# A change to a kernel

A Trainium2 kernel in raw Bass. Each change is traced through the code before it is run; then its result is given, and at the end why.

## The inputs

From the reference program:

~~~python
D_MODEL = 1024
BATCH = 1
SEQ = 512
DEPTH = 2
N_HEADS = 16
N_KV_HEADS = 2
HEAD_DIM = 64
GROUP = N_HEADS // N_KV_HEADS
ROT_DIM = HEAD_DIM // 4
ROPE_THETA = 500000.0
WINDOW = 128
BLOCK = 128
CONV_CH = D_MODEL // 2
CONV_WIDTH = 31
D_FF = -(-(8 * D_MODEL) // (3 * 256)) * 256
EPS = 1e-6
Q_W = N_HEADS * HEAD_DIM
KV_W = N_KV_HEADS * HEAD_DIM
IN_W = Q_W + 2 * KV_W + 2 * CONV_CH + 2 * D_MODEL
SPLITS = tuple(int(s) for s in np.cumsum([Q_W, KV_W, KV_W, CONV_CH, CONV_CH, D_MODEL])[:])
DEPTH_2 = 1
CHUNK = 128
RET_HEADS = 4
RET_DK = 128
RET_DV = 256
RET_QK_W = RET_HEADS * RET_DK
RET_V_W = RET_HEADS * RET_DV
SGU_GROUPS = 4
SGU_W = 1024
SGU_GW = SGU_W // SGU_GROUPS
D_FF_2 = 2816
CONV_W = 3
ROPE_BASE = 10000.0
IN_SPLITS = (RET_QK_W, RET_QK_W, RET_V_W, RET_V_W, SGU_W, SGU_W, D_MODEL, D_MODEL)
IN_W_2 = sum(IN_SPLITS)
_drawn_inputs = setup_inputs
def setup_inputs(seed=0):
    out = dict(first_inputs(seed))
    for name, value in second_inputs(seed + 1).items():
        if name != "x":
            out[name + "_2"] = value
    return out
def setup_inputs(seed=0):
    import zlib
    import numpy as np
    out = dict(_drawn_inputs(seed))
    spreads = {}
    factors = {'norm_mix': 3.009,
     'q_norm': 8.0,
     'k_norm': 8.0,
     'sinks': 18.089,
     'conv_ln_g': 3.41,
     'conv_ln_b': 3.681,
     'sgu_ln_b_2': 20.338,
     'b_spatial_2': 19.359,
     'conv_b_2': 4.06,
     'sgu_ln_g_2': 5.611,
     'g_post_mix_2': 3.79,
     'g_pre_ffn_2': 3.029,
     'g_post_ffn_2': 4.334}
    for name, (base, spread) in spreads.items():
        noise = np.random.default_rng([zlib.crc32(name.encode()), seed]).standard_normal(out[name].shape)
        drawn = base * np.exp(spread * noise) if base else spread * noise
        out[name] = __import__('jax').numpy.asarray(drawn.astype(out[name].dtype))
    for name, factor in factors.items():
        out[name] = (out[name] * factor).astype(out[name].dtype)
    return out
~~~

## The kernel

This version passes the check below. Parts that the changes do not touch are left out, as marked.

~~~python
from contextlib import ExitStack, contextmanager
import concourse.bass as bass
from concourse import mybir
import numpy as np
ALU = mybir.AluOpType
ACT = mybir.ActivationFunctionType
F32 = mybir.dt.float32
F32R = mybir.dt.float32r
P = 128
D = 1024
T = 512
KT = D // P
# ... lines 13 to 20 left out
FT = FF // P
# ... lines 22 to 26 left out
CH = 2048
# ... lines 28 to 42 left out
KEPT = 12
# ... lines 44 to 47 left out
N_CHUNKS = DEPTH * L_CHUNKS + S_CHUNKS
# ... lines 49 to 59 left out
    def count(self, sem):
        if sem.name not in self.counts:
            self.counts[sem.name] = Count(self.eng, sem)
        return self.counts[sem.name]
# ... lines 64 to 82 left out
        self.eng, self.sem, self.base, self.n = eng, sem, 0, 0
    def up(self, by=1):
        self.n += by
        return by
    def skip(self, by=1):
        self.n += by
    def next(self, by=1):
        self.n += by
        return self.base + self.n
    def now(self, back=0):
        return self.base + (self.n - back)
def program(nc, W, X, CONST, PARL, PARS, ROPE1, ROPE2, SGT, DIST, GOUT, OUT, strides):
    with ExitStack() as ctx:
# ... lines 96 to 103 left out
        raw = sb("w_raw", [P, 2, CH])
# ... lines 105 to 112 left out
        rstd = sb("rstd", [P, T])
# ... lines 114 to 116 left out
        tA = sb("tA", [P, T + 2])
        tB = sb("tB", [P, T + 2])
        tC = sb("tC", [P, T])
# ... lines 120 to 135 left out
        _, _, w3 = phase(("act_hi__", [P, FT, T], F32), ("act__", [P, FT - 2, T], F32), ("w_third_sum", [P, 2, CH // 4], F32))
# ... lines 137 to 180 left out
        def sem(name):
            return ctx.enter_context(nc.semaphore(name))
        s_x0 = sem("first_tile_loaded")
        s_xk = [sem("second_tile_loaded"), sem("third_tile_loaded"), sem("fourth_tile_loaded"),
                sem("two_tiles_loaded"), sem("x_loaded")]
        s_more = sem("first_more_loaded")
        s_rest = sem("first_rest_loaded")
        s_cst = sem("constants_loaded")
        s_par = sem("params_loaded")
# ... lines 190 to 195 stand in the diff
        s_half = sem("half_done")
        s_mmf = sem("tile_taken")
        s_ms = sem("misc_ready")
        s_msf = sem("misc_taken")
        s_fn = sem("scalar_value")
        s_val = sem("vector_value")
# ... lines 202 to 234 left out
        s_ao = sem("scalar_own")
        s_do = sem("vector_own")
# ... lines 237 to 252 left out
        s_so = sem("weight_operand_ready")
        s_ds = sem("weight_sum_by_vector")
# ... lines 255 to 257 left out
        s_sm = sem("strassen_product_ready")
        s_sc = sem("product_copied")
        s_sv = sem("product_taken")
# ... lines 261 to 287 left out
        OP = CH // 4
        A12, A22, A21, A11 = (slice(i * OP, (i + 1) * OP) for i in range(4))
# ... lines 290 to 315 left out
        def _(e):
            L = Loops(e, "sp", strides)
            w_free, raw_q, k_in, k_turned = (L.count(s) for s in (s_w, s_qr, s_kr, s_kt))
            operands = L.count(s_so)
            def load_free(n, slot, read, cols=CH):
                e.wait_ge(s_so, read)
                e.dma_start(raw[:, slot, 0:cols],
                            W[bass.ds(n, 1), :, 0:cols].rearrange("a p c -> (a p) c")).then_inc(s_raw[slot], 16)
# ... lines 324 to 326 left out
            def swap_halves(dst, src, told):
                for to, at in ((slice(0, DK // 2), slice(DK // 2, DK)), (slice(DK // 2, DK), slice(0, DK // 2))):
                    e.dma_start(dst[to, :], src[at, :]).then_inc(told, 16)
            def load(n, slot, cols=CH):
                e.wait_ge(s_w, w_free.next())
                e.dma_start(raw[:, slot, 0:cols],
                            W[bass.ds(n, 1), :, 0:cols].rearrange("a p c -> (a p) c")).then_inc(s_raw[slot], 16)
# ... lines 334 to 337 left out
            def first_weights(cs, landed):
                e.dma_start(raw[:, 0, cs], W[0:1, :, cs].rearrange("a p c -> (a p) c")).then_inc(landed, 16)
            def x_tiles(a, b, landed):
                e.dma_start(x[:, a:b, :], X[a:b].rearrange("k p t -> p k t")).then_inc(landed, 16)
# ... lines 342 to 347 left out
            first_weights(slice(CH // 2, CH), s_rest)
# ... lines 349 to 351 left out
            with L.loop(0, DEPTH) as l:
# ... lines 353 to 355 left out
                e.dma_start(parl[:], PARL[bass.ds(l, 1)].rearrange("a p c -> (a p) c")).then_inc(s_par, 16)
# ... lines 357 to 371 left out
                for c in range(QT):
                    e.wait_ge(s_qr, raw_q.next())
                    swap_pairs(swapped1, ssum[:])
                    load(n + (9 + c), (c + 1) % 2)
                load(n + (9 + QT), 1)
# ... lines 377 to 390 stand in the diff
                        pair_weights(n + (gate_up + 4) + i * 2 + c, c, operands.now(-1), operands.now(-3))
                        operands.skip(5)
                load_free(n + (L_CHUNKS - L_DOWN), 0, operands.now(-1), HALF)
                operands.skip(5)
                load_free(n + (L_CHUNKS - L_DOWN + 1), 1, operands.now(-1), HALF)
                operands.skip(2)
# ... lines 397 to 417 left out
            for hd in range(RH):
                for i, (to, src, told) in enumerate(((rqx, tA, s_sw), (ssum, tB, s_sk))):
                    e.wait_ge(s_mmf, DEPTH * L_MM + 8 + 8 + 8 + 16 + 2 + 4 * hd + i + 1)
                    swap_halves(to[:], src[:, 0:T], told)
# ... lines 422 to 431 left out
            for j in range(2 * TB):
                b, cs = j // 2, slice(j % 2 * T, j % 2 * T + T)
                e.wait_ge(s_fin, j + 1)
                e.dma_start(OUT[:, b, cs], zr[:, b, cs]).then_inc(s_out, 16)
            e.wait_ge(s_out, 16 * 2 * TB)
        @block.gpsimd
        def _(e):
            L = Loops(e, "pool", strides)
            sq_in, added, zeroed = L.count(s_sq), L.count(s_sum), L.count(s_zs)
            zero, own = L.count(s_zero), L.count(s_po)
# ... lines 442 to 452 stand in the diff
                e.dma_start(w3[:, a, :], W[n:n + 1, :, A11].rearrange("a p c -> (a p) c"),
                            accum_op=ALU.add).then_inc(s_a3[a], 16)
            def add_squares():
                e.wait_ge(s_zs, zeroed.next())
                for k in range(KT - 1):
# ... lines 458 to 463 left out
            def q_scale():
# ... lines 465 to 473 left out
                e.tensor_tensor(r, r, t, ALU.mult).then_inc(s_qn, scale.up())
            e.memset(tD[:], 0.0).then_inc(s_po, own.up())
            e.memset(tC[:, 0:P], 1.0).then_inc(s_po, own.up())
            e.memset(tC[:, P:2 * P], 0.0).then_inc(s_po, own.up())
            e.wait_ge(s_po, own.now())
            for kv, r in enumerate(kv_rows):
                e.memset(tC[r, P + kv * HD:P + kv * HD + HD], 1.0).then_inc(s_po, own.up())
# ... lines 481 to 483 left out
            for l in range(0, DEPTH):
# ... lines 485 to 489 left out
                for r in raws:
# ... lines 491 to 495 left out
                for r in raws:
                    r.skip(16 * (L_DOWN // 2))
                add_squares()
        @block.scalar
        def _(e):
# ... lines 501 to 506 stand in the diff
            root, gel, par, r2 = L.count(s_rs), L.count(s_gel), L.count(s_par), L.count(s_r2)
            high, sums = L.count(s_sh), L.count(s_ds)
            done, copies = L.count(s_sm), L.count(s_sc)
            thirds = [L.count(s_a3[0]), L.count(s_a3[1])]
            firsts = [L.count(s_a1[0]), L.count(s_a1[1])]
# ... lines 512 to 516 left out
            misc_taken.skip(1)
            def prep(slot, cols=CH, after_half=False):
                e.wait_ge(s_raw[slot], raws[slot].next(16))
# ... lines 520 to 523 left out
                e.activation(whi[:, slot, 0:cols], raw[:, slot, 0:cols], ACT.Copy).then_inc(s_whi, whi_out.up())
            def prep_out(c):
                e.wait_ge(s_raw[c % 2], raws[c % 2].next(16))
                e.wait_ge(s_mm, tiles.now())
                e.activation(wo[:, c, 0, :], raw[:, c % 2, :], ACT.Copy).then_inc(s_whi, whi_out.up())
            def prep_part(cs):
                e.activation(whi[:, 0, cs], raw[:, 0, cs], ACT.Copy).then_inc(s_whi, whi_out.up())
            def prep_rest():
                prep_part(slice(CH // 2, CH))
            def inverse_root(src, dst, signal=None):
                e.activation(src, src, ACT.Ln).then_inc(s_ao, own.up())
                e.wait_ge(s_ao, own.now())
                told = signal or fn
                e.activation(dst, src, ACT.Exp, scale=-0.5).then_inc(told.sem, told.up())
            def hi(dst, src, scale=1.0):
                e.activation(dst, src, ACT.Copy, scale=scale).then_inc(s_fn, fn.up())
# ... lines 540 to 544 left out
            def head_root():
                e.wait_ge(s_msf, misc_taken.next())
                e.activation(ks, kt, ACT.Ln).then_inc(s_ao, own.up())
                e.wait_ge(s_ao, own.now())
                e.activation(kr, ks, ACT.Exp, scale=-0.5).then_inc(s_ao, own.up())
                e.wait_ge(s_ao, own.now())
                e.activation(ks, kr, ACT.Square).then_inc(s_r2, r2.up())
            def up_gate(slot, cols=CH):
                tiles.skip(2)
                prep(slot, cols)
                e.wait_ge(s_mmf, taken.next(2))
                e.activation(tC[:], tB[:, 0:T], ACT.Sigmoid).then_inc(s_fn, fn.up())
            def exps(s, h):
                e.wait_ge(s_m, mxs.next())
                head = 2 * s + h
                hs = slice(4 * h, 4 * h + 4)
                e.activation(es[:, hs], ng[:, hs], ACT.Exp, bias=parl[:, A_SINK + head:A_SINK + head + 1])
                for n in range(TB):
# ... lines 563 to 565 left out
                    last = e.activation(p, p, ACT.Exp, bias=ng[:, j:j + 1], accum_out=ls[:, j:j + 1])
# ... lines 567 to 576 left out
            def raw_query():
                e.wait_ge(s_mm, tiles.next())
                e.activation(sq[:, 0, :], mm[0][:], ACT.Square).then_inc(s_sqq, sqq.up())
                e.activation(ssum[:], mm[0][:], ACT.Copy, scale=parl[:, A_QN:A_QN + 1]).then_inc(s_qr, raw_q.up())
            def scale_guess():
                e.wait_ge(s_hm, means.next())
                e.activation(qs[:, 1, :], qs[:, 0, :], ACT.Ln).then_inc(s_ao, own.up())
                e.wait_ge(s_ao, own.now())
                e.activation(qs[:, 1, :], qs[:, 1, :], ACT.Exp, scale=-0.5).then_inc(s_qx, guess.up())
# ... lines 586 to 592 left out
            for cs, told in ((slice(0, CH // 4), s_raw[0]), (slice(CH // 4, CH // 2), s_more)):
                e.dma_start(raw[:, 0, cs], W[0:1, :, cs].rearrange("a p c -> (a p) c")).then_inc(told, 16)
            e.preload_act_table_set(LN_EXP)
            e.wait_ge(s_po, 5)
            e.activation(onr[:, :, :], tC[:, 0:2 * P].rearrange("p (a b) -> p a b", a=2), ACT.Copy).then_inc(s_one, 1)
# ... lines 598 to 620 left out
            for l in range(0, DEPTH):
                e.preload_act_table_set(LN_EXP)
                e.wait_ge(s_msf, misc_taken.next())
                e.activation(rstd[:], ems, ACT.Ln).then_inc(s_ao, own.up())
                e.wait_ge(s_ao, own.now())
                e.activation(rstd[:], rstd[:], ACT.Exp, scale=-0.5).then_inc(s_fn, fn.up())
# ... lines 627 to 631 left out
                e.activation(sq[:, 1, :], pr[:, 0, 0:2, :].rearrange("p a b -> p (a b)"),
                             ACT.Square).then_inc(s_ao, own.up())
                e.wait_ge(s_ao, own.now())
# ... lines 635 to 690 left out
                misc_taken.skip(1)
                for t, dst in enumerate((tA[:, 0:T], tC[:], tD[:], sq[:, 0, :])):
# ... lines 693 to 696 left out
                e.wait_ge(s_msf, misc_taken.next())
                inverse_root(tB[:, 0:T], rstd_c)
                for t in range(CT):
                    e.wait_ge(s_val, val.next())
                    silu = e.activation(y[:, t, :], y[:, t, :], ACT.Silu, scale=parl[:, A_LG + t:A_LG + t + 1],
# ... lines 702 to 704 left out
                    else:
                        silu.then_inc(s_ao, own.up())
                        e.wait_ge(s_ao, own.now())
# ... lines 708 to 719 left out
                        prep(m // 4)
                def high_of(n, src):
                    e.activation(spot(whi, n), src, ACT.Copy).then_inc(s_sh, high.up())
                def copied_out(dst, src, product):
                    e.wait_ge(s_sm, done.now(-product))
# ... lines 725 to 730 stand in the diff
                    e.wait_ge(s_ds, sums.next())
                    e.activation(first_and_second_sum(whi), raw[:, p % 2, 2 * OP:CH], ACT.Copy).then_inc(s_sh, high.up())
                def other_highs(p):
                    e.activation(twelve_and_twenty_two(whi, p),
                                 raw[:, p % 2, 0:2 * OP].rearrange("p (b c) -> p b c", b=2),
                                 ACT.Copy).then_inc(s_sh, high.up())
                def third_high(p):
                    e.wait_ge(s_a3[p % 2], thirds[p % 2].next(16))
                    high_of(4, w3[:, p % 2, :])
# ... lines 740 to 742 left out
                def squared(m, d):
                    e.wait_ge(s_sum, added.next())
                    square(x[:, m, :], d)
                e.preload_act_table_set(LN_EXP)
                e.wait_ge(s_val, val.next())
                for k in range(HK):
# ... lines 749 to 754 left out
                    squared(k, 0)
# ... lines 756 to 760 left out
                    else:
                        landed(0)
                        e.wait_ge(s_mm, tiles.now())
                        high_of(0, raw[:, 0, A11])
# ... lines 765 to 771 left out
                    squared(HK + k, 1)
                    if k == 2:
                        e.wait_ge(s_ds, sums.next())
                        high_of(1, raw[:, 0, A21])
                        high_of(2, tA[:, 0:T])
                        high_of(3, raw[:, 0, A12])
# ... lines 778 to 780 left out
                high_of(6, raw[:, 0, A22])
# ... lines 782 to 787 left out
                e.wait_ge(s_ds, sums.next())
                high_of(5, tC[:])
                copied_out(copy_2[0], bank_x[0], 3)
                token_high(B22, k, x[:, KT - 1, second_half], g)
                copied_out(copy_5[0], bank_z[0], 2)
# ... lines 793 to 827 stand in the diff
                    e.wait_ge(s_val, val.next())
                    hi(tile(acth, m), tile(actf, m))
                def silu():
                    e.wait_ge(s_val, val.next())
                    e.activation(tC[:], tA[:, 0:T], ACT.Silu).then_inc(s_fn, fn.up())
                def gated_pair(p, m, split):
                    last = p == FT - 1
                    e.wait_ge(s_ds, sums.next())
                    e.wait_ge(s_sm, done.now(1))
                    high_of(5, raw[:, p % 2, A12])
# ... lines 838 to 844 stand in the diff
                    copied_out(copy_5[p % 2], bank_z[p % 2], 1)
                    copied_out(copy_2[p % 2], bank_x[p % 2], 3)
                    if not last:
# ... lines 848 to 853 stand in the diff
                        act_high(m)
                for p in range(2, FT):
                    gated_pair(p, p - 1, p > KEPT)
                def prep_down(slot, product):
                    landed(slot)
                    e.wait_ge(s_sm, done.now(-product))
                    e.activation(whi[:, slot, 0:HALF], raw[:, slot, 0:HALF], ACT.Copy).then_inc(s_whi, whi_out.up())
# ... lines 861 to 863 left out
                e.wait_ge(s_sm, done.now(-4))
# ... lines 865 to 870 left out
                done.skip(7)
# ... lines 872 to 892 left out
            for i in range(2):
                prep(0, after_half=True)
                if i == 0:
                    e.wait_ge(s_msf, misc_taken.next())
                    inverse_root(tD[:], rstd[:], signal=root)
# ... lines 898 to 906 left out
            inverse_root(mv[:, :, 1:2], mv[:, :, 1:2])
# ... lines 908 to 927 left out
            e.activation(sm[:, 1, :], sm[:, 0, :], ACT.Exp, scale=-1.0).then_inc(s_fn, fn.up())
# ... lines 929 to 933 left out
            def decay_table(hd):
                e.wait_ge(s_val, val.next())
                e.activation(dtab[:, hd, :], dtab[:, hd, :], ACT.Exp).then_inc(s_fn, fn.up())
# ... lines 937 to 945 left out
            def head_squares():
                for d in range(2):
                    e.wait_ge(s_val, val.next())
                    e.activation(sq[:, d, :], (tC, tD)[d][:], ACT.Square).then_inc(s_fn, fn.up())
                e.wait_ge(s_val, val.next())
                hi(sumh[:], sq[:, 0, :])
            def output_root():
                e.preload_act_table_set(LN_EXP)
                e.wait_ge(s_msf, misc_taken.next())
# ... lines 955 to 1025 left out
            def root_half(hs):
                e.wait_ge(s_msf, misc_taken.next())
# ... lines 1028 to 1055 left out
            e.wait_ge(s_msf, misc_taken.next())
# ... lines 1057 to 1060 left out
            def gelu():
                taken.skip(2)
                e.wait_ge(s_val, val.next())
                e.activation(tC[:], tC[:], ACT.Gelu_apprx_tanh).then_inc(s_fn, fn.up())
# ... lines 1065 to 1097 left out
        def _(e):
            L = Loops(e, "dve", strides)
            whi_in, w_out, tiles, taken = L.count(s_whi), L.count(s_w), L.count(s_mm), L.count(s_mmf)
            misc, misc_taken, fn, val = L.count(s_ms), L.count(s_msf), L.count(s_fn), L.count(s_val)
# ... lines 1102 to 1105 left out
            raw_q, sums, means, scale, dens = (L.count(s) for s in (s_qr, s_hs, s_hm, s_qn, s_rl))
# ... lines 1107 to 1109 left out
            highs, operands, wsums = L.count(s_sh), L.count(s_so), L.count(s_ds)
            done, copies, products = L.count(s_sm), L.count(s_sc), L.count(s_sv)
# ... lines 1112 to 1115 left out
            e.sem_inc(s_sv, 8)
# ... lines 1117 to 1119 left out
            e.sem_inc(s_msf, 1)
# ... lines 1121 to 1137 left out
            def take(dst, bank, op_in=None):
                e.wait_ge(s_mm, tiles.next())
                TT(dst, four[bank], rstd[:] if op_in is None else op_in, ALU.mult).then_inc(s_mmf, taken.up())
# ... lines 1141 to 1148 left out
            def lo(dst, src, hi_, out=None):
                e.wait_ge(s_fn, fn.next())
                told = out or sub
# ... lines 1152 to 1212 left out
            for l in range(0, DEPTH):
# ... lines 1214 to 1249 left out
                def newton():
                    e.wait_ge(s_r2, r2.next())
                    e.wait_ge(s_msf, misc_taken.now())
# ... lines 1253 to 1278 left out
                TS(kt, kt, 1.0 / HD, None, ALU.mult).then_inc(s_msf, misc_taken.up())
# ... lines 1280 to 1304 left out
                for c in range(QT):
# ... lines 1306 to 1323 left out
                    e.wait_ge(s_hs, sums.next())
# ... lines 1325 to 1329 left out
                    TT(tC[:], swapped1, rope1[:, 1, :], ALU.mult).then_inc(s_do, own.up())
                    e.wait_ge(s_mmf, taken.now())
                    e.wait_ge(s_do, own.now())
                    TT(qr[:, c % 2, :], tB[:, 0:T], tC[:], ALU.add).then_inc(s_q, qo.up())
# ... lines 1334 to 1347 left out
                TT(tC[:], y[:, 0, :], y[:, 1, :], ALU.add).then_inc(s_do, own.up())
# ... lines 1349 to 1355 left out
                TT(tC[:], tC[:], y[:, 2, :], ALU.add).then_inc(s_do, own.up())
                convolve(TAPS_B[5])
                e.wait_ge(s_do, own.now())
                TT(tC[:], tC[:], y[:, 3, :], ALU.add).then_inc(s_rot, rot.up())
# ... lines 1360 to 1362 left out
                TS(tB[:, 0:T], mi[:], 1.0 / CONV_CH, None, ALU.mult).then_inc(s_msf, misc_taken.up())
                e.wait_ge(s_msf, misc_taken.now())
# ... lines 1365 to 1371 left out
                TT(tA[:, 0:T], tA[:, 0:T], sq[:, 0, :], ALU.add).then_inc(s_rot, rot.up())
# ... lines 1373 to 1409 left out
                def low_of(n, src):
                    e.wait_ge(s_sh, highs.next())
                    TT(spot(wlo, n), src, r32(spot(whi, n)), ALU.subtract).then_inc(s_so, operands.up())
# ... lines 1413 to 1415 left out
                def new_x_by_halves(m, d):
                    e.wait_ge(s_mm, tiles.next())
                    for h, told in ((second_half, val), (first_half, taken)):
                        TT(x[:, m, h], mm[d][:, h], x[:, m, h], ALU.add).then_inc(told.sem, told.up())
# ... lines 1420 to 1438 left out
                def second_sum(p):
                    a = p % 2
                    e.wait_ge(s_a1[a], firsts[a].next(16))
                    e.wait_ge(s_so, operands.now(1))
                    TT(raw[:, a, A11], raw[:, a, A11], raw[:, a, A21], ALU.add).then_inc(s_ds, wsums.up())
# ... lines 1444 to 1450 left out
                def first_lows(p):
                    e.wait_ge(s_sh, highs.next())
                    TT(first_and_second_sum(wlo), raw[:, p % 2, 2 * OP:CH], r32(first_and_second_sum(whi)),
                       ALU.subtract).then_inc(s_so, operands.up())
                def other_lows(p):
                    e.wait_ge(s_sh, highs.next())
                    TT(twelve_and_twenty_two(wlo, p), raw[:, p % 2, 0:2 * OP].rearrange("p (b c) -> p b c", b=2),
                       r32(twelve_and_twenty_two(whi, p)), ALU.subtract).then_inc(s_so, operands.up())
                def fourth_sum(p, second):
                    a = p % 2
                    e.wait_ge(s_so, operands.now())
                    TT(raw[:, a, A12], raw[:, a, A12], second, ALU.add).then_inc(s_ds, wsums.up())
                def gate_sum(p, product):
                    e.wait_ge(s_sm, done.now(-product))
                    e.wait_ge(s_sc, copies.now(-3))
                    halves = lambda t: t.rearrange("p (h c) -> p h c", h=2)
                    TT(halves(tA[:, 0:T]), banks_yz[p % 2], halves(copies_12[p % 2]), ALU.add).then_inc(s_sv, products.up())
                    copies.skip(3)
                def gate_scaled():
                    TT(tA[:, 0:T], tA[:, 0:T], rstd[:], ALU.mult).then_inc(s_val, val.up())
                def gate_takes(p, product):
                    gate_sum(p, product)
                    e.wait_ge(s_sv, products.now())
                    gate_scaled()
                def act_of(p, m, product, told, silu):
                    e.wait_ge(s_fn, silu)
                    e.wait_ge(s_sm, done.now(-product))
                    TT(tile(actf, m, 0, TH), bank_x[p % 2], tC[:, 0:TH], ALU.mult).then_inc(s_sv, products.up())
                    TT(tile(actf, m, TH, T), tB[:, 0:TH], tC[:, TH:T], ALU.mult).then_inc(told.sem, told.up())
                def act_low(m):
                    lo(tile(actl, m), tile(actf, m), tile(acth, m))
                def up_takes(p, product, copy):
                    e.wait_ge(s_sm, done.now(-product))
                    e.wait_ge(s_sc, copies.now(-copy))
                    TT(tB[:, 0:TH], bank_x[p % 2], copy_5[p % 2], ALU.add).then_inc(s_sv, products.up())
                TS(minus_g, parl[:, A_GF:A_GF + KT], -1.0, None, ALU.mult).then_inc(s_val, val.up())
                e.wait_ge(s_val, val.now())
                for k in range(HK - 1):
# ... lines 1489 to 1493 left out
                    if k == 2:
                        e.wait_ge(s_a1[0], firsts[0].next(16))
                        TT(tA[:, 0:T], raw[:, 0, A11], raw[:, 0, A21], ALU.add).then_inc(s_ds, wsums.up())
                        e.wait_ge(s_ds, wsums.now())
                        TT(tC[:], raw[:, 0, A12], tA[:, 0:T], ALU.add).then_inc(s_ds, wsums.up())
# ... lines 1499 to 1509 left out
                low_of(0, raw[:, 0, A11])
                low_of(1, raw[:, 0, A21])
                low_of(2, tA[:, 0:T])
                new_x(k, 0)
                difference(k)
                low_of(3, raw[:, 0, A12])
# ... lines 1516 to 1521 left out
                low_of(6, raw[:, 0, A22])
                sum_token_low(T3, k)
                low_of(4, w3[:, 0, :])
                low_of(5, tC[:])
                token_low(B22, k, x[:, KT - 1, second_half], g)
                sum_token_low(T4, k)
                low_of(0, raw[:, 1, A11])
                low_of(1, raw[:, 1, A21])
                up_takes(0, 5, 3)
# ... lines 1531 to 1556 stand in the diff
                    low_of(5, raw[:, p % 2, A12])
                    low_of(0, raw[:, (p + 1) % 2, A11])
                    silu = fn.next()
                    low_of(4, w3[:, p % 2, :])
                    second_sum(p + 1)
                    act_of(p - 1, m, 2, val if split else own, silu)
# ... lines 1563 to 1566 left out
                    fourth_sum(p + 1, raw[:, (p + 1) % 2, A11])
                    up_takes(p, 5, 2)
                    done.skip(7)
# ... lines 1570 to 1574 left out
                low_of(5, raw[:, 1, A12])
                silu = fn.next()
                low_of(4, w3[:, 1, :])
                act_of(FT - 2, FT - 2, 2, val, silu)
                act_low(FT - 2)
                up_takes(FT - 1, 5, 2)
# ... lines 1581 to 1589 left out
                done.skip(7)
# ... lines 1591 to 1594 left out
                def down(m, d, cols=HALF):
# ... lines 1596 to 1601 left out
                    scaled = (tA, tB)[d][:, 0:T]
                    TT(scaled, mm[d][:], rstd[:], ALU.mult).then_inc(s_mmf, taken.up())
# ... lines 1604 to 1654 left out
            for c in range(KT // 2):
# ... lines 1656 to 1658 left out
                TT(tD[:], tA[:, 0:T], us[:, ct, :], ALU.mult).then_inc(s_val, val.up())
# ... lines 1660 to 1709 left out
            def turn_a(dst, src, scale):
                e.wait_ge(s_mmf, taken.now())
                STT(dst[:], src[:, 0:T], scale, rope2[:, 0, :], ALU.mult, ALU.mult).then_inc(s_do, own.up())
            def turn_b(dst, src, swap, landed, scale, dst_hi, dst_lo):
                e.wait_ge(landed.sem, landed.next(32))
                STT(src[:, 0:T], swap[:], scale, rope2[:, 1, :], ALU.mult, ALU.mult).then_inc(s_do, own.up())
# ... lines 1716 to 1718 left out
            def output_variance():
                e.wait_ge(s_ms, misc.next())
                TS(sq[:, 0, :], mi[:], 1.0 / DV, EPS * DV * DV, ALU.mult, ALU.add).then_inc(s_msf, misc_taken.up())
# ... lines 1722 to 1729 left out
            for hd in range(RH):
# ... lines 1731 to 1771 left out
                e.tensor_copy(tC[:], ob[:]).then_inc(s_val, val.up())
# ... lines 1773 to 1798 left out
            for m in range(KT):
                take(tA[:, 0:T], m % 2, ar[:, m, :])
                e.wait_ge(s_mmf, taken.now())
                TT(tD[:], tA[:, 0:T], msgu[:, m, :], ALU.add).then_inc(s_val, val.up())
# ... lines 1803 to 1808 left out
            for cs, told, by in ((slice(0, CH // 2), s_oh, 1), (slice(CH // 2, CH), s_w, w_out.up())):
                TT(wo[:, 1, 1, cs], raw[:, 1, cs], r32(wo[:, 1, 0, cs]), ALU.subtract).then_inc(told, by)
# ... lines 1811 to 1819 left out
            def half_norm(hs):
                e.wait_ge(s_ms, misc.next())
                TS(tD[:, hs], mi[:, hs], 1.0 / D, EPS, ALU.mult, ALU.add).then_inc(s_msf, misc_taken.up())
# ... lines 1823 to 1874 left out
            def take_up(src, bank):
                e.wait_ge(s_mm, tiles.next())
                TT(src[:, 1:T + 1], bank, rstd[:], ALU.mult).then_inc(s_mmf, taken.up())
# ... lines 1878 to 1882 left out
            def gated_product():
                e.wait_ge(s_do, own.now())
                e.wait_ge(s_fn, fn.next())
                TT(tD[:], tC[:], tD[:], ALU.mult).then_inc(s_val, val.up())
            def gated_conv(m, b0, c):
                take_up(tA, up_banks[c][0])
                three_taps(b0, tA, tC).then_inc(s_val, val.up())
# ... lines 1890 to 1901 left out
            three_taps(B_CV + 8 * (FT - 1), tA, tC).then_inc(s_val, val.up())
# ... lines 1903 to 1908 left out
            for b, pair in enumerate(rows):
                for d, bank in enumerate(pair):
                    cs = slice(d * T, d * T + T)
# ... lines 1912 to 1915 left out
                    TT(zr[:, b, cs], bank, gout[:, cs], ALU.mult).then_inc(s_do, own.up())
                e.wait_ge(s_fn, fn.next())
                e.wait_ge(s_do, own.now())
                for d in range(2):
                    cs = slice(d * T, d * T + T)
# ... lines 1921 to 1923 left out
        def _(e):
            L = Loops(e, "pe", strides)
            w_in, tiles, half, taken = L.count(s_w), L.count(s_mm), L.count(s_half), L.count(s_mmf)
            misc, misc_taken, inp, sub, rot = (L.count(s) for s in (s_ms, s_msf, s_in, s_sub, s_rot))
# ... lines 1928 to 1930 left out
            sums, k_turned, k_doubled = (L.count(s) for s in (s_hs, s_kt, s_kd))
            combos, operands, done = L.count(s_cmb), L.count(s_so), L.count(s_sm)
            copies, products, kept = L.count(s_sc), L.count(s_sv), L.count(s_cv)
# ... lines 1934 to 1944 left out
            def product(bank, slot, at, hi_, lo_, ks, ready=None, first=True, last=True):
                for j, k in enumerate(ks):
                    if ready is not None:
                        told = ready[k >= KEPT] if isinstance(ready, tuple) else ready
                        e.wait_ge(told.sem, told.next())
# ... lines 1950 to 1953 left out
            def out_tile(bank, slot, at, hi_, lo_, n_k, ready=None):
                e.wait_ge(s_mmf, taken.next())
                product(bank, slot, at, hi_, lo_, range(n_k), ready).then_inc(s_mm, tiles.up())
            def small(lhs, rhs, src=None):
                if src is not None:
                    e.wait_ge(src.sem, src.next())
                e.wait_ge(s_msf, misc_taken.next())
                MM(mi[:], lhs, rhs, start=True, stop=True).then_inc(s_ms, misc.up())
            def sum_halves(j, low):
                e.wait_ge(s_rot, rot.next())
                e.wait_ge(s_msf, misc_taken.next())
                MM(mi[:], onr[:, j, :], sumh[:], start=True, stop=False)
                MM(mi[:], onr[:, j, :], low, start=False, stop=True).then_inc(s_ms, misc.up())
            def tile_with_sum(bank, slot, at, n, low, j=0):
# ... lines 1968 to 1970 left out
                product(bank, slot, at + n, xh, xl, range(n, KT), first=False).then_inc(s_mm, tiles.up())
# ... lines 1972 to 1975 left out
            def first_pair():
# ... lines 1977 to 1981 left out
                for d in range(2):
                    e.wait_ge(s_w, w_in.next())
                    product(2 + d, 1, KT * d, xh, xl, range(KT)).then_inc(s_mm, tiles.up())
                    if d == 0:
                        e.wait_ge(s_cst, 16)
                        e.wait_ge(s_msf, misc_taken.now(-1))
# ... lines 1988 to 1997 left out
            def down():
                def two(ready):
                    for d in range(2):
                        e.wait_ge(s_w, w_in.next())
                        e.wait_ge(s_mmf, taken.next())
                        if ready is not None:
                            e.wait_ge(s_sv, products.now(0 if d else 3))
# ... lines 2005 to 2012 left out
            def times(out, n, o, start, ready=None):
                for k in range(HK):
                    if ready is not None:
                        e.wait_ge(s_cmb, combos.now(-ready(k)))
                    a = slice(k * P, k * P + P)
                    ins = mm3(out, spot(whi, n)[:, a], spot(wlo, n)[:, a], token_operand(HIGH, o, k),
                              token_operand(LOW, o, k), start and k == 0, k == HK - 1, skip_group_check=True)
                ins.then_inc(s_sm, done.up())
            def operand(n):
                e.wait_ge(s_so, operands.now(-n))
            def first_gated_pair():
                later = lambda i: lambda k: 7 * k + i
                e.wait_ge(s_mmf, taken.now(-1))
                operand(1)
                times(bank_x[0], 0, B11, True, later(1))
                operand(2)
                times(bank_z[0], 1, T1, True, later(2))
                e.wait_ge(s_sc, copies.now(-1))
                operand(3)
                times(bank_x[0], 2, T2, False, later(4))
                operand(4)
                times(bank_y[0], 3, B21, True, later(3))
                e.wait_ge(s_sc, copies.now(-2))
                operand(6)
                times(bank_x[0], 4, T3, False, later(5))
                e.wait_ge(s_sc, copies.now(-3))
                operand(7)
                times(bank_z[0], 5, B22, False, later(6))
                operand(8)
# ... lines 2042 to 2044 left out
                products.skip(1)
            def second_gated_pair():
                e.wait_ge(s_sv, products.now(2))
                operand(9)
                times(bank_z[1], 1, T1, True)
                combos.skip(7 * HK)
                e.wait_ge(s_sv, products.now())
                e.wait_ge(s_cmb, combos.now())
                times(bank_x[0], 6, T4, False)
                sum_halves(0, ssr[:])
# ... lines 2055 to 2067 stand in the diff
                times(bank_x[0], 0, B11, True)
                operands.skip(16)
                copies.skip(3)
                products.skip(3)
            def gated_pair(p):
                a = p % 2
                last = p == FT - 1
                e.wait_ge(s_sv, products.now(2))
                operand(-1)
                times(bank_z[a], 1, T1, True)
                e.wait_ge(s_sv, products.now())
# ... lines 2079 to 2081 left out
                operand(0)
                times(bank_y[a], 3, B21, True)
                e.wait_ge(s_sc, copies.now(-3))
                operand(2 if last else 3)
# ... lines 2086 to 2088 left out
                e.wait_ge(s_sv, products.now(-3 if last else -2))
# ... lines 2090 to 2093 left out
                operands.skip(2 if last else 5)
                copies.skip(3)
                products.skip(5 if last else 3)
            def attend(s):
                heads = (slice(0, 64), slice(64, 128))
# ... lines 2099 to 2104 left out
                for n in range(TB):
                    w0 = P if n == 0 else 0
                    qt = slice(n * P, (n + 1) * P)
                    kb = slice(max(n - 1, 0) * P, (n + 1) * P)
# ... lines 2109 to 2112 left out
            def head_sums():
# ... lines 2114 to 2116 left out
                ins.then_inc(s_hs, sums.up())
# ... lines 2118 to 2124 left out
            def weigh(s):
                if s == QT - 1:
                    e.wait_ge(s_pc, copied.next(2))
                for j in range(TB):
                    n = 2 * P if j + 1 < TB else P
                    cs = slice(256 * j, 256 * j + n)
                    for h in range(2):
                        ins = MM(ob[h * HD:(h + 1) * HD, j * P:j * P + n], va[:, j, s // 4, 0:HD], pt[:, h, cs],
# ... lines 2133 to 2208 left out
            def token_major(slot, bank, b, ready=None, free=taken):
                e.wait_ge(free.sem, free.next())
# ... lines 2211 to 2273 left out
            def retain(hd):
# ... lines 2275 to 2287 left out
                for mb in range(TB):
                    cs = slice(mb * P, (mb + 1) * P)
# ... lines 2290 to 2296 left out
                for d, dst in ((0, ob[:]), (1, spf[0][:, 0:T])):
                    for mb in range(TB):
                        cs = slice(d * P, (d + 1) * P)
# ... lines 2300 to 2322 left out
            def small_half(hs):
                e.wait_ge(s_rot, rot.next())
                e.wait_ge(s_msf, misc_taken.next())
# ... lines 2326 to 2460 left out
def kernel(**inputs):
# ... lines 2462 to 2464 left out
    W = np.zeros((N_CHUNKS, P, CH), np.float32)
# ... lines 2466 to 2474 left out
        W[at[0]] = m[:, c0:c0 + 256].reshape(KT, P, 256).transpose(1, 0, 2).reshape(P, CH)
# ... lines 2476 to 2543 left out
        W[at[0]] = a["w_down_2"][2 * c * P:2 * (c + 1) * P].reshape(2, P, D).transpose(1, 0, 2).reshape(P, CH)
# ... lines 2545 to 2572 left out
~~~

## The check

Each version is built for the chip and then run in the instruction-level simulator with its race detector on. The run must end, and the outputs must be finite and agree with the reference within bounds. A version can fail by a data race, a semaphore race, a deadlock, NaN or inf, wrong values, a read of memory that it has not written, or a refusal by the build. The simulator fills memory that was never written with NaN and refuses most reads of bytes that still belong to an earlier tile. The race detector takes semaphore waits and drains, with what follows from them, as order. Queue order serves between TensorE's matmuls and transposes, except in the row-tile case below; on another engine it does not order a compute instruction's write after an earlier compute instruction's read, whatever the distance. It also counts as data races, when nothing orders them, two engines on one PSUM bank and 32-partition quadrant, reads included; two matmuls from different row tiles of one tiling mode into one bank and quadrant; and two Pool instructions in which different Q7 cores both read or both write the same 16 partitions, the cores being counted from each operand's start partition. A wait on an engine's compute instruction covers its earlier compute instructions. Most reads of SBUF or PSUM bytes last written under another tensor's name are refused, padding included.

## Change 1, to the kernel above

~~~diff
--- before.py
+++ after.py
@@ -190,6 +190,7 @@
         s_tab = sem("sgu_tables_loaded")
         s_tab2 = sem("ret_tables_loaded")
         s_raw = [sem("raw_loaded0"), sem("raw_loaded1")]
+        s_front = [sem("front_half_loaded0"), sem("front_half_loaded1")]
         s_whi = sem("w_hi_ready")
         s_w = sem("w_ready")
         s_mm = sem("tile_ready")
@@ -377,14 +378,17 @@
                 gate_up = GATE_UP
                 stage(n + (10 + QT), (gate_up + 2 - 10 - QT) // 2)
                 def pair_weights(n_pair, slot, free, free_third):
-                    load_free(n_pair, slot, free)
+                    e.wait_ge(s_so, free)
+                    for cs, told in ((slice(2 * OP, CH), s_front[slot]), (slice(0, 2 * OP), s_raw[slot])):
+                        e.dma_start(raw[:, slot, cs],
+                                    W[bass.ds(n_pair, 1), :, cs].rearrange("a p c -> (a p) c")).then_inc(told, 16)
                     e.wait_ge(s_so, free_third)
                     e.dma_start(w3[:, slot, :], W[bass.ds(n_pair, 1), :, A21].rearrange("a p c -> (a p) c")).then_inc(s_w3[slot], 16)
                 for slot in range(2):
                     e.dma_start(w3[:, slot, :],
                                 W[bass.ds(n + (gate_up + slot), 1), :, A21].rearrange("a p c -> (a p) c")).then_inc(s_w3[slot], 16)
                 pair_weights(n + (gate_up + 2), 0, operands.now(-5), operands.now(-6))
-                pair_weights(n + (gate_up + 3), 1, operands.now(-13), operands.now(-12))
+                pair_weights(n + (gate_up + 3), 1, operands.now(-12), operands.now(-13))
                 operands.skip(16)
                 with L.loop(0, L_GU // 2 - 2) as i:
                     for c in range(2):
@@ -442,11 +446,16 @@
             guess, scale = L.count(s_qx), L.count(s_qn)
             begun = [L.count(s_w3[0]), L.count(s_w3[1])]
             raws = [L.count(s_raw[0]), L.count(s_raw[1])]
+            fronts = [L.count(s_front[0]), L.count(s_front[1])]
             e.sem_inc(s_sum, 2)
             added.skip(2)
             def sums_by_dma(l, p):
                 a, n = p % 2, l * L_CHUNKS + GATE_UP + p
-                e.wait_ge(s_raw[a], raws[a].next(16))
+                raws[a].skip(16)
+                if p < 2:
+                    e.wait_ge(s_raw[a], raws[a].now())
+                else:
+                    e.wait_ge(s_front[a], fronts[a].next(16))
                 e.dma_start(raw[:, a, A21], W[n:n + 1, :, A22].rearrange("a p c -> (a p) c"),
                             accum_op=ALU.add).then_inc(s_a1[a], 16)
                 e.wait_ge(s_w3[a], begun[a].next(16))
@@ -501,6 +510,7 @@
             L = Loops(e, "act", strides)
             whi_out, tiles, half, taken = L.count(s_whi), L.count(s_mm), L.count(s_half), L.count(s_mmf)
             raws = [L.count(s_raw[0]), L.count(s_raw[1])]
+            fronts = [L.count(s_front[0]), L.count(s_front[1])]
             misc_taken, fn, val, own = L.count(s_msf), L.count(s_fn), L.count(s_val), L.count(s_ao)
             sqq, sq_out, added = L.count(s_sqq), L.count(s_sq), L.count(s_sum)
             scores, mxs, ex, turned, copied, gate = (L.count(s) for s in (s_s, s_m, s_e, s_pt, s_pc, s_ga))
@@ -725,6 +735,8 @@
                     e.activation(dst, src, ACT.Copy).then_inc(s_sc, copies.up())
                 def landed(slot):
                     e.wait_ge(s_raw[slot], raws[slot].next(16))
+                def front_landed(slot):
+                    e.wait_ge(s_front[slot], fronts[slot].next(16))
                 def token_high(o, k, src, scale=1.0):
                     hi(token_operand(HIGH, o, k), src, scale)
                 def first_and_second_high(p):
@@ -793,35 +805,38 @@
                 sum_token_high(T4, k)
                 landed(1)
                 high_of(0, raw[:, 1, A11])
-                squared(KT - 1, 1)
                 e.wait_ge(s_a1[1], firsts[1].next(16))
                 firsts[1].skip(16 * (FT // 2 - 1))
                 high_of(1, raw[:, 1, A21])
+                squared(KT - 1, 1)
                 sum_hi()
                 e.wait_ge(s_ds, sums.next())
                 high_of(2, raw[:, 1, A11])
                 copied_out(copy_1[1], bank_x[1], 7)
+                e.wait_ge(s_ds, sums.next())
+                e.wait_ge(s_sm, done.now(-6))
+                high_of(5, tA[:, 0:T])
                 e.wait_ge(s_sm, done.now(-4))
                 other_highs(1)
                 done.skip(7)
                 copied_out(copy_5[1], bank_z[1], 1)
                 e.wait_ge(s_sm, done.now(2))
                 third_high(1)
+                e.wait_ge(s_sm, done.now())
+                front_landed(0)
+                high_of(0, raw[:, 0, A11])
+                e.wait_ge(s_msf, misc_taken.next())
+                e.activation(tC[:], tC[:], ACT.Ln).then_inc(s_ao, own.up())
                 copied_out(copy_2[1], bank_x[1], 3)
-                e.wait_ge(s_ds, sums.next())
-                e.wait_ge(s_sm, done.now(1))
-                high_of(5, raw[:, 1, A12])
-                e.wait_ge(s_msf, misc_taken.next())
-                inverse_root(tC[:], rstd[:])
+                e.wait_ge(s_ao, own.now())
+                e.activation(rstd[:], tC[:], ACT.Exp, scale=-0.5).then_inc(s_fn, fn.up())
                 e.preload_act_table_set(SILU)
-                e.wait_ge(s_sm, done.now())
-                landed(0)
-                high_of(0, raw[:, 0, A11])
                 e.wait_ge(s_val, val.next())
                 e.activation(tC[:], tA[:, 0:T], ACT.Silu).then_inc(s_fn, fn.up())
                 e.wait_ge(s_sm, done.now(-3))
                 first_and_second_high(2)
                 e.wait_ge(s_sm, done.now(-4))
+                landed(0)
                 other_highs(2)
                 done.skip(7)
                 def act_high(m):
@@ -838,7 +853,7 @@
                     copied_out(copy_1[p % 2], bank_x[p % 2], 0)
                     if not last:
                         e.wait_ge(s_sm, done.now())
-                        landed((p + 1) % 2)
+                        front_landed((p + 1) % 2)
                         high_of(0, raw[:, (p + 1) % 2, A11])
                     silu()
                     third_high(p)
@@ -848,6 +863,7 @@
                         e.wait_ge(s_sm, done.now(-3))
                         first_and_second_high(p + 1)
                         e.wait_ge(s_sm, done.now(-4))
+                        landed((p + 1) % 2)
                         other_highs(p + 1)
                         done.skip(7)
                     if split:
@@ -1531,26 +1547,29 @@
                 add_square(KT - 2)
                 add_square(KT - 1)
                 second_sum(1)
+                e.wait_ge(s_ds, wsums.now())
+                TT(tA[:, 0:T], raw[:, 1, A12], raw[:, 1, A11], ALU.add).then_inc(s_ds, wsums.up())
                 lo(ssr[:], ssum[:], sumh[:], rot)
                 low_of(2, raw[:, 1, A11])
+                low_of(5, tA[:, 0:T])
                 other_lows(1)
-                low_of(4, w3[:, 1, :])
-                fourth_sum(1, raw[:, 1, A11])
                 mean_square(D, tC[:])
+                e.wait_ge(s_so, operands.now(1))
                 gate_sum(0, 6)
                 done.skip(7)
-                low_of(5, raw[:, 1, A12])
+                low_of(4, w3[:, 1, :])
+                low_of(0, raw[:, 0, A11])
                 e.wait_ge(s_sv, products.now())
                 e.wait_ge(s_fn, fn.next())
                 gate_scaled()
-                low_of(0, raw[:, 0, A11])
                 first_silu = fn.next()
                 second_sum(2)
                 act_of(0, 0, 2, own, first_silu)
                 first_lows(2)
+                e.wait_ge(s_do, own.now())
+                up_takes(1, 5, 2)
                 other_lows(2)
                 fourth_sum(2, raw[:, 0, A11])
-                up_takes(1, 5, 2)
                 done.skip(7)
                 def gated_pair(p, m, split):
                     gate_takes(p - 1, 1)
@@ -2055,13 +2074,12 @@
                 e.wait_ge(s_sc, copies.now(-1))
                 operand(10)
                 times(bank_x[1], 2, T2, False)
-                operand(11)
+                operand(12)
                 times(bank_y[1], 3, B21, True)
                 e.wait_ge(s_sc, copies.now(-3))
-                operand(12)
+                operand(13)
                 times(bank_x[1], 4, T3, False)
                 e.wait_ge(s_sc, copies.now(-2))
-                operand(13)
                 times(bank_z[1], 5, B22, False)
                 operand(14)
                 e.wait_ge(s_sv, products.now(-2))
~~~

### Trace

1. The diff, hunk by hunk.
- Hunk 1: new semaphores `s_front[0..1]`.
- Hunk 2 (SP): `pair_weights` loads `raw[:, slot]` in two DMAs, columns 1024:2048 (A21, A11) on `s_front`, columns 0:1024 (A12, A22) on `s_raw`. Pair 3 now waits for `s_so` 12 (raw) and 13 (`w3`).
- Hunk 3 (Pool): `sums_by_dma` waits on `s_front` for p ≥ 2 and skips `raws`.
- Hunks 4, 5 (ACT): `fronts`, `front_landed`.
- Hunk 6 (ACT): pair 1 reordered; `high_of(5, tA)` comes early; `inverse_root` is split around `copied_out`; `landed(0)` moves before `other_highs(2)`.
- Hunks 7, 8 (ACT): `front_landed` before `high_of(0)`, `landed` before `other_highs`.
- Hunk 9 (DVE): the fourth sum of pair 1 goes into `tA`; lows reordered; new waits on `s_ds`, `s_so`, `s_do`; `up_takes(1)` moves up.
- Hunk 10 (PE): operand numbers 12, 13; one wait removed.

2. Counts of the load semaphores. Pairs 2 to 21 use `pair_weights`: 10 per slot per layer, 160 on each `s_front`. Pool calls `fronts[a].next(16)` once per p ≥ 2. ACT calls `front_landed(0)` for pair 2, and `gated_pair(p)` for p = 2..20 covers pairs 3..21. `landed` is still called once per pair, so `raws` is unchanged. Can two DMAs be in flight on one `s_front`? The load of pair p+2 waits on an `s_so` count that follows `other_lows(p)`, which follows ACT's `landed`, `front_landed` and, through `s_a1`, Pool's wait. The increments are ordered behind both waits.

3. Readers of the back half. DVE reads A12 and A22 in `other_lows` after `s_sh` from `other_highs`, now behind `landed`. `fourth_sum` follows `other_lows` by `s_so`. Pool's accumulate writes only A21, in the front half; its A22 comes from `W`. `second_sum` reads the front half after `s_a1`. Every reader has its half landed.

4. Pairing of `s_sh` and `s_so`. ACT order from pair 1: high 0, high 1, high 2, high 5, `other_highs(1)`, `third_high(1)`, high 0 (pair 2), first-and-second, others. DVE order: low 0, low 1, low 2, low 5, `other_lows(1)`, low 4, low 0, `first_lows`, `other_lows`. These match one to one. `s_so` values: pair 0 gives 1..7, then 8 (A11), 9 (A21), 10 (low 2), 11 (low 5), 12 (other lows), 13 (low 4), 14 (pair 2 low 0), 15, 16. PE: `operand(10)` for spot 2, `operand(12)` for spot 3, `operand(13)` for spot 4; spot 5 is count 11, covered by 13, so the removed wait is not needed. SP: the last reader of `raw[:, 1]` is count 12, which also covers the earlier DVE sum into `tA`; the last reader of `w3[:, 1]` is count 13. Both agree with hunk 2.

5. `s_ds`. DVE: two sums of pair 0, `second_sum(1)` = 3, new sum = 4, `second_sum(2)` = 5. ACT waits 3 before `high_of(2)`, 4 before `high_of(5, tA)`, 5 in `first_and_second_high(2)`. Totals hold.

6. `tA` as the new sum's target. Earlier readers: the second sum of pair 0, ACT `high_of(2, tA)` and DVE `low_of(2, tA)` (count 3). `second_sum(1)` waits `operands.now(1)` = 8, which covers all three. Later writer: `gate_sum(0, 6)`. At that line `operands.n` = 12, so `operands.now(1)` = 11, the count of `low_of(5, tA)`, which itself waited for ACT's read. That added wait closes the hazard. `tA` is fp32 SBUF, legal on both engines.

7. Overwrites of `whi` spots against PE. `s_sm` counts: pair 0 products are 1 (spot 0), 2 (spot 1), 3 (spot 2), 4 (spot 3), 5 (spot 4), 6 (spot 5); 7 is pair 1's B11 into `bank_x[1]`, from `copied_out(copy_1[1], bank_x[1], 7)`; the lines are left out. Then 8 (z1, T1), 9 (x0, T4), 10 (x1, T2), 11 (y1), 12 (x1, T3), 13 (z1, B22), 14 (x0, B11). `high_of(5, tA)` waits 6 and has already waited 7. After `done.skip(7)`, `done.now()` = 7 frees spot 0 before `high_of(0)`. `third_high(1)` waits 5. `other_highs(1)` is unchanged; `twelve_and_twenty_two` is left out.

8. Deadlock? Product 8 needs count 9, produced after high 1, which now precedes `squared(KT - 1, 1)`. `copied_out(copy_5[1], …, 1)` needs 8. `copied_out(copy_2[1], …, 3)` needs product 10, which needs count 10 and copy 4, both earlier. `mean_square` needs `sum_halves`, which needs `rot` from `lo(ssr…)`, earlier on DVE. Product 9 needs `s_cmb` and `s_sv` from before the hunk. `gate_sum(0, 6)` comes before low 4, needing only product 6 and copy 3. ACT's `Exp` waits on nothing DVE issues after `gate_scaled`. Product 14 needs count 14 and `s_sv` from `act_of(0)`, which waits for `silu` and product 9. No cycle appears.

9. PSUM banks. Does the moved `gate_sum(0, 6)` meet an ACT read on the same bank? It reads `banks_yz[0]` after copy 3, the last ACT read of pair 0's banks; ACT then reads `bank_x[1]` and `bank_z[1]`. Before the change nothing ordered `gate_sum` with `copy_2[1]` except `low_of(5)`, which came after it, so the banks of the two slots must already be disjoint in use; their definitions are left out. `up_takes(1, 5, 2)`: `done.n` = 7, waits 12; `copies.n` = 3 after `gate_sum`, waits 5. ACT's `copy_2[1]` is copy 6 and reads `bank_x[1]`. Is copy 6 ordered before `up_takes`? Product 12 waits `copies.now(-3)` = 6, and `up_takes` waits 12. Closed by that chain.

10. `tB` in the moved `up_takes(1)`. It writes `tB[:, 0:TH]`, read by the second instruction of `act_of(0…)`, which increments `s_do`. The added `e.wait_ge(s_do, own.now())` orders the write behind that read. The order of `s_sv` increments is unchanged: `gate_sum`, `act_of`, `up_takes`.

11. Split root. `Ln` on `tC` increments `s_ao`; `Exp` waits `own.now()`; `copied_out` between them uses other counts. `Silu` writes `tC` after `s_val` from `gate_scaled`, which waited for `Exp`. `mean_square` writes `tC` after `low_of(5, tC)` (count 7): `second_sum(1)` waited 8. Ordered.

12. `wlo` spot 5: `low_of(5, tA)` follows ACT's wait on product 6. `low_of(0, raw[:, 0, A11])` against `second_sum(2)`, which overwrites A11: at that line `operands.n` = 14, so `operands.now(1)` = 13, the count of low 4. Before the change the sequence was low 5 (13), low 0 (14), and the wait was also 13. In the steady loop low 4 follows low 0 and `now(1)` names low 0. For pair 1, low 0 = 8, low 1 = 9, wait 8. For pair 2 `first_silu` is only counted, not waited, before `second_sum(2)`. `s_a1[0]` follows Pool's wait only. In the old code `low_of(0)` stood directly before `second_sum(2)` with wait 13, unordered by that wait; DVE lines 1499 to 1521 are partly left out and may hold no further count. In the new code `gate_scaled` waits `fn` from `Exp`, after `copy_2[1]`, product 10, count 10: not 14. By the printed counts the read at 14 is unordered in both versions; the passing version shows the same gap.

13. Weighing. Counts, pairings and moved accesses close. The one open item is step 12: the write of `raw[:, 0, A11]` in `second_sum(2)` after DVE's read at count 14 with a wait of 13. It was unchanged in count by the diff, but the old read was the immediately preceding instruction and now `gate_scaled` lies between. The check takes no queue order on the DVE for a write after an earlier read, at any distance, so the printed lines do not separate the versions. The riskiest new access that closes is `gate_sum` overwriting `tA`, closed by `e.wait_ge(s_so, operands.now(1))`. The forecast is a pass, with a data race at step 12 as the residual risk.

Verdict before the run: it passes the check (chance of passing: 66 in 100).

### Result

The version passed the check. It also gave the right result on a Trainium2 chip.

## Why change 1 passed

A near version failed with a data race:

~~~text
RaceCondition: Single-core race (core 0)
READ(tA) without proper synchronization with prior op WRITE(tA) which is DVE instruction #553, but this READ is only synchronized with DVE instructions through #552.
Prior Instruction I-5117 : DVE TensorTensor wait:S[product_copied]>=3 out=[dt.float32@tA_set:[[514, 128], [1, 512]]] in=[dt.float32@sp0_set:[[1024, 128], [512, 2], [1, 256]], dt.float32@tD_set:[[512, 128], [1, 512]]] op=AluOpType.add  update:S[product_taken]++1
[cut]
~~~

From that version to this one:

~~~diff
--- before.py
+++ after.py
@@ -1560,4 +1560,5 @@
                 low_of(4, w3[:, 1, :])
                 low_of(0, raw[:, 0, A11])
+                e.wait_ge(s_sv, products.now())
                 e.wait_ge(s_fn, fn.next())
                 gate_scaled()
@@ -1566,4 +1567,5 @@
                 act_of(0, 0, 2, own, first_silu)
                 first_lows(2)
+                e.wait_ge(s_do, own.now())
                 up_takes(1, 5, 2)
                 other_lows(2)
~~~

The weak places are the DVE instructions that the change reordered around the scratch tiles `tA` and `tB`. The check gives no order by queue position on that engine; only a semaphore wait or an explicit drain orders them.

`gate_sum(0, 6)` writes `tA` and increments `s_sv`; `gate_scaled` then reads `tA`. `e.wait_ge(s_sv, products.now())` keeps that right. It stood in the earlier kernel too, and the change keeps it. The near version lacks it: the message names the prior write to `tA` with `wait:S[product_copied]>=3` and `product_taken` incremented, which is `gate_sum`, DVE #553. The reader is cut from the message; by the printed lines it is `gate_scaled`, the next read of `tA`, synchronized only through #552; its wait on `s_fn` follows ACT's chain, which does not include `gate_sum`. The Trainium skill, "VectorE: DVE Perf Modes", states that a same-engine read after write can see stale data without a semaphore, though one intervening DVE op removed it in its measurements; two lows intervene here, and no chip run of the near version is shown.

The added `e.wait_ge(s_do, own.now())` orders `up_takes(1, 5, 2)` writing `tB` behind the read in `act_of(0, ...)`; its removal alone is not run.

The trace in hindsight. The forecast was right. Steps 4, 6, 9 and 10 carried it; the trace never tested `gate_sum` against `gate_scaled`, the pair the near version broke.

Step 12 counted correctly and left its point open. `second_sum` first waits `s_a1`, so `firsts[a].next(16)`, then `operands.now(1)`; with n = 14 that is 13, as counted, yet in steady pairs it names low 0. By the printed counts the read at 14 has no printed closing wait; the check reported no race there, so the residual risk named in step 13 did not occur.

Step 7 (product 7, `twelve_and_twenty_two`) and step 9 (bank layout) rested on left-out lines.

To carry over. When DVE instructions are reordered in raw Bass, check for each moved read or write of a scratch tile that a semaphore wait or an explicit drain covers the earlier DVE instruction on that tile; a wait on another engine's count covers it only if that engine's chain passed through it or through a later DVE compute instruction.
